# A change to a kernel

A Trainium2 kernel in Tile. Each change is traced through the code before it is run; then its result is given, and at the end why.

## The inputs

From the reference program:

~~~python
D_MODEL = 1024
BATCH = 1
SEQ = 2048
DEPTH = 1
DEC_BATCH = 1
DEC_SEQ = 64
PAST_LEN = 4096
CHUNK = 64
QBLK = 128
SB_HEADS = 8
SB_HEAD_DIM = 128
SB_WIDTH = SB_HEADS * SB_HEAD_DIM
POOL_WINDOWS = (2, 4, 8, 16)
POOL_GROUPS = len(POOL_WINDOWS)
POOL_WIDTH = D_MODEL
POOL_GROUP_DIM = POOL_WIDTH // POOL_GROUPS
POOL_BUF = max(POOL_WINDOWS) - 1
IN_COLS = 4 * SB_WIDTH + 2 * POOL_WIDTH + 2 * D_MODEL
EPS = 1e-6
kernel_name = "stickbreak_pool_gated_hybrid_step"
_drawn_inputs = setup_inputs
def setup_inputs(seed: int = 0) -> dict:
    key = jax.random.key(seed)
    ks = jax.random.split(key, 13)
    f = jnp.float32
    nrm = lambda k, s, sc: jax.random.normal(k, s, f) * sc
    return {
        "x_prompt": nrm(ks[0], (BATCH, SEQ, D_MODEL), 1.0),
        "x_sample": nrm(ks[1], (DEC_BATCH, DEC_SEQ, D_MODEL), 1.0),
        "cache_k": nrm(ks[2], (DEPTH, DEC_BATCH, PAST_LEN, SB_HEADS, SB_HEAD_DIM), 1.0),
        "cache_v": nrm(ks[3], (DEPTH, DEC_BATCH, PAST_LEN, SB_HEADS, SB_HEAD_DIM), 1.0),
        "state_pool": nrm(ks[4], (DEPTH, DEC_BATCH, POOL_BUF, POOL_WIDTH), 1.0),
        "norm_g": 1.0 + nrm(ks[5], (DEPTH, D_MODEL), 0.05),
        "w_in": nrm(ks[6], (DEPTH, D_MODEL, IN_COLS), D_MODEL ** -0.5),
        "w_pool": nrm(ks[7], (DEPTH, POOL_GROUPS, POOL_GROUP_DIM, POOL_GROUP_DIM), POOL_GROUP_DIM ** -0.5),
        "pool_scale": 1.0 + nrm(ks[8], (DEPTH, POOL_WIDTH), 0.1),
        "w_br_a": nrm(ks[9], (DEPTH, SB_WIDTH, D_MODEL), SB_WIDTH ** -0.5),
        "w_br_b": nrm(ks[10], (DEPTH, POOL_WIDTH, D_MODEL), POOL_WIDTH ** -0.5),
        "w_out": nrm(ks[11], (DEPTH, D_MODEL, D_MODEL), D_MODEL ** -0.5),
        "final_g": 1.0 + nrm(ks[12], (D_MODEL,), 0.05),
    }
def setup_inputs(seed=0):
    import zlib
    import numpy as np
    out = dict(_drawn_inputs(seed))
    spreads = {}
    factors = {'cache_k': 5.235}
    for name, (base, spread) in spreads.items():
        noise = np.random.default_rng([zlib.crc32(name.encode()), seed]).standard_normal(out[name].shape)
        drawn = base * np.exp(spread * noise) if base else spread * noise
        out[name] = __import__('jax').numpy.asarray(drawn.astype(out[name].dtype))
    for name, factor in factors.items():
        out[name] = (out[name] * factor).astype(out[name].dtype)
    return out
~~~

## The kernel

This version passes the check below. Parts that the changes do not touch are left out, as marked.

~~~python
from contextlib import ExitStack
import concourse.bass as bass
import concourse.tile as tile
from concourse import bass_utils, mybir
from concourse.masks import make_identity
from concourse._compat import with_exitstack
F32 = mybir.dt.float32
F32R = mybir.dt.float32r
AF = mybir.ActivationFunctionType
ALU = mybir.AluOpType
PSUM = bass.MemoryType.PSUM
DRAM = bass.MemoryType.DRAM
P = 128
D = 1024
KT = D // P
H = 8
DH = 128
SEQ = 2048
DEC = 64
PAST = 4096
RA = SEQ // 2 + DEC
RB = SEQ // 2
R = SEQ + DEC
WINDOWS = (2, 4, 8, 16)
BUF = 15
EPS = 1e-6
SCALE = DH ** -0.5
NEG = -1e30
OFF_Q, OFF_K, OFF_V, OFF_GA, OFF_U, OFF_GB, OFF_M = (i * 1024 for i in range(7))
GROUPS_A = ((0, 512), (512, 256), (768, 320))
GROUPS_B = ((0, 512), (512, 512))
FINE_A = ((0, 256), (256, 256), (512, 256), (768, 320))
FINE_B = ((0, 256), (256, 256), (512, 256), (768, 256))
NR = 352
WFORMS = ("b11", "b21", "t2", "t1", "t3", "b22", "t4")
# ... lines 36 to 42 left out
):
# ... lines 44 to 50 left out
    dram = ctx.enter_context(tc.tile_pool(name="dram", bufs=1, space=DRAM))
    aT_d = dram.tile([D, R], F32, name="aT_d")
    bT_d = dram.tile([D, R], F32, name="bT_d")
    gb_d = dram.tile([D, R], F32, name="gb_d")
    sm_d = dram.tile([2 * D, R], F32, name="sm_d")
    mp_d = dram.tile([D, R], F32, name="mp_d")
    m_d = dram.tile([D, R], F32, name="m_d")
    tw_d = dram.tile([3, 4, D // 2, D // 2], F32, name="tw_d")
    const = ctx.enter_context(tc.tile_pool(name="const", bufs=1))
    ident = const.tile([P, P], F32, name="ident")
    make_identity(nc, ident)
    identr = const.tile([P, P], F32R, name="identr")
    rstd = const.tile([P, 17], F32, name="rstd")
    def split(hi, lo, src, eng=None):
        if eng == "v":
            nc.vector.tensor_copy(hi, src)
        else:
            nc.scalar.copy(hi, src)
        (nc.gpsimd if eng == "g" else nc.vector).tensor_tensor(lo, src, hi.bitcast(F32), op=ALU.subtract)
    def rsqrt_of_mean(out, ss, tmp):
        v = tmp[0]
        nc.vector.tensor_scalar(v, ss, 1.0 / D, EPS, op0=ALU.mult, op1=ALU.add)
        nc.scalar.activation(tmp[1], v, AF.Sqrt)
        nc.vector.reciprocal(out, tmp[1])
        nc.vector.tensor_tensor(tmp[1], out, out, op=ALU.mult)
        nc.vector.tensor_tensor(tmp[1], tmp[1], v, op=ALU.mult)
        nc.vector.tensor_scalar(tmp[1], tmp[1], -0.5, 1.5, op0=ALU.mult, op1=ALU.add)
        nc.vector.tensor_tensor(out, out, tmp[1], op=ALU.mult)
    def row_tile(half, i):
        if half == 0 and i == 8:
            return xs, DEC
        r0 = half * 1024 + i * P
        return xp[r0:r0 + P], P
    clock = [0.0]
    waiting = []
    def mm_ns(n):
        return max(107.0, n * 0.4167)
    def defer(delay, fn):
        waiting.append((clock[0] + delay, fn))
    def settle(final=False):
        for w in [w for w in waiting if final or w[0] <= clock[0]]:
            waiting.remove(w)
            clock[0] += w[1]() or 0.0
    def run(*gens):
        gens = [[g, t, 0.0] for g, t in gens if g is not None]
        while gens:
            g = min(gens, key=lambda x: x[2] / x[1])
            try:
                ns = next(g[0])
                g[2] += ns
                clock[0] += ns
            except StopIteration:
                gens.remove(g)
            settle()
    def chain(*gs):
        for g in gs:
            yield from g
    def take(gen, ns):
        t = 0.0
        while t < ns:
            try:
                d = next(gen)
            except StopIteration:
                return
            t += d
            yield d
    with ExitStack() as front:
        pool = front.enter_context(tc.tile_pool(name="front", bufs=1, side="left"))
        psum = front.enter_context(tc.tile_pool(name="fpsum", bufs=2, space=PSUM))
        sidex = ExitStack()
        side = sidex.enter_context(tc.tile_pool(name="side", bufs=1, side="right"))
        attx = ExitStack()
        attp = attx.enter_context(tc.tile_pool(name="attp", bufs=1, side="right"))
        def stage(name):
            return side.tile([P, 528], F32, name=name, tag="st", bufs=4)
        def outgoing(name):
            return pool.tile([P, 512], F32, name=name, tag="out", bufs=3)
        mask2 = side.tile([P, DEC], F32R, name="mask2")
        ident2 = side.tile([P, DEC], F32, name="ident2")
        pscale = side.tile([P, KT], F32, name="pscale")
        icnt = side.tile([P, 16], F32, name="icnt")
        hist = side.tile([P, KT, BUF], F32, name="hist")
        shist = side.tile([P, KT, BUF], F32, name="shist")
        ss = pool.tile([P, 17], F32, name="ss")
        sq = [pool.tile([P, 17], F32, name=f"sq{i}") for i in range(2)]
        nc.vector.memset(ss, 1.0)
        nc.scalar.activation(sq[0], ss, AF.Sqrt)
        hhi = pool.tile([P, KT, RA], F32R, name="hhi")
        hlo = pool.tile([P, KT, RA], F32R, name="hlo")
        def square_sum(c, b, m, xt):
            jk = attp.tile([P, 528], F32, name="jk", tag="be", bufs=8)
            acc = pool.tile([P, 1], F32, name="acc", tag="acc", bufs=4)
            nc.scalar.activation(jk[0:m, 0:512], xt[0:m, 0:512], AF.Square,
                                 accum_out=ss[0:m, c:c + 1] if b == 0 else acc[0:m])
            if b == 1:
                nc.vector.tensor_tensor(ss[0:m, c:c + 1], ss[0:m, c:c + 1], acc[0:m], op=ALU.add)
        def root(c0, n):
            rsqrt_of_mean(rstd[:, c0:c0 + n], ss[:, c0:c0 + n], [t[:, c0:c0 + n] for t in sq])
        def load_x(half, i, b, t):
            src, m = row_tile(half, i)
            nc.sync.dma_start(t[0:m, 0:512], src[:, b * 512:(b + 1) * 512])
            return m
        def norm_gain():
            g = []
            for b in range(2):
                g.append(attp.tile([P, 528], F32, name="g_bc", tag="be", bufs=8))
                nc.sync.dma_start(g[b][:, 0:512], norm_g[0:1, b * 512:(b + 1) * 512].broadcast_to([P, 512]))
            return g
        def normalise(half, i, b, m, xt, gain):
            c = half * 9 + i
            x = xt[0:m, 0:512]
            if b and c > 1:
                nc.vector.tensor_scalar(x, x, rstd[0:m, c:c + 1], None, op0=ALU.mult)
                nc.gpsimd.tensor_tensor(x, x, gain[b][0:m, 0:512], op=ALU.mult)
            else:
                nc.vector.scalar_tensor_tensor(x, x, rstd[0:m, c:c + 1], gain[b][0:m, 0:512],
                                               op0=ALU.mult, op1=ALU.mult)
        def transposed_h(i, b, m, xt):
            tr = psum.tile([P, 512], F32, name="tr")
            trv = tr.rearrange("p (j r) -> p j r", j=4)
            for j in range(4):
                nc.tensor.transpose(trv[:, j, 0:m], xt[0:m, j * P:(j + 1) * P], ident[0:m, 0:m])
            split(hhi[:, b * 4:b * 4 + 4, i * P:i * P + m], hlo[:, b * 4:b * 4 + 4, i * P:i * P + m],
                  trv[:, :, 0:m])
            return 436.0
        x0 = {}
        gain0 = []
        def prepare_x0(i0, i1):
            for i in range(i0, i1):
                m = DEC if i == 8 else P
                if 4 <= i < 8:
                    both = attp.tile([P, 2, 512], F32, name="xt2", tag="v", bufs=4)
                for b in range(2):
                    if i < 4:
                        xt = attp.tile([P, 512], F32, name="xt", tag=("khi", "klo")[b], bufs=4)
# ... lines 186 to 198 left out
        def build_h0(i0, i1):
            for i in range(i0, i1):
                for b in range(2):
                    yield transposed_h(i, b, DEC if i == 8 else P, x0[i, b])
        def stats1():
            for i in range(8):
                for b in range(2):
                    xt = stage("xs")
                    load_x(1, i, b, xt)
                    square_sum(9 + i, b, P, xt)
                yield 1.0
            root(9, 8)
        def build_h1(i0, i1):
            gain = norm_gain()
            for i in range(i0, i1):
                for b in range(2):
                    xt = attp.tile([P, 528], F32, name="xb", tag="be", bufs=8)
                    load_x(1, i, b, xt)
                    normalise(1, i, b, P, xt, gain)
                    yield transposed_h(i, b, P, xt)
        def load_w(src, kts, width, eng=None):
            whi = pool.tile([P, kts, width], F32R, name="whi", tag="whi", bufs=2)
            wlo = pool.tile([P, kts, width], F32R, name="wlo", tag="wlo", bufs=2)
            sv = src.rearrange("(k p) c -> p k c", p=P)
            step = 512 // width
            for k in range(0, kts, step):
                raw = pool.tile([P, step, width], F32, name="raw", tag="raw", bufs=3)
                nc.sync.dma_start(raw, sv[:, k:k + step, :])
                split(whi[:, k:k + step], wlo[:, k:k + step], raw, eng)
            return whi, wlo
        def proj(groups, slabs, eng=None):
            ws = [load_w(win[:, col:col + P], KT, P, eng) for col, _ in slabs]
            for g, (c0, n) in enumerate(groups):
                for (whi, wlo), (_, evac) in zip(ws, slabs):
                    ps = psum.tile([P, 512], F32, name="pj")
# ... lines 234 to 241 left out
        def groups_of(half):
            return GROUPS_A if half == 0 else GROUPS_B
        def slab_ns(half):
            return 24 * sum(mm_ns(n) for _, n in groups_of(half))
        def gate_evac(half, dst, row, silu):
            def evac(g, c0, n, ps):
                s = outgoing("sgm")
                nc.scalar.activation(s[:, 0:n], ps[:, 0:n], AF.Sigmoid)
                if silu:
                    nc.vector.tensor_tensor(s[:, 0:n], ps[:, 0:n], s[:, 0:n], op=ALU.mult)
                r0 = half * RA + c0
                nc.sync.dma_start(dst[row:row + P, r0:r0 + n], s[:, 0:n])
            return evac
        def merge_gate(half, c):
            return (OFF_M + c * P, gate_evac(half, sm_d, c * P, False))
        def branch_gate(half, c):
            return (OFF_GB + c * P, gate_evac(half, gb_d, c * P, True))
        def pool_group(half, gi):
# ... lines 260 to 262 left out
            wraw = pool.tile([P, 2, 256], F32, name="wraw", tag="raw", bufs=3)
            nc.sync.dma_start(wraw, w_pool[0, gi].rearrange("(k p) c -> p k c", p=P))
            wphi = side.tile([P, 2, 256], F32R, name="wphi")
            wplo = side.tile([P, 2, 256], F32R, name="wplo")
            split(wphi, wplo, wraw)
            def pooled(hi, lo, t0, n, ext, start):
                cur, width = ext, 1
                while width < w:
                    nxt = side.tile([P, 528], F32, name=f"s{2 * width}")
                    c0 = BUF - w + 2 * width
                    nc.vector.tensor_tensor(nxt[:, c0:BUF + n], cur[:, c0:BUF + n],
                                            cur[:, c0 - width:BUF + n - width], op=ALU.add)
                    cur, width = nxt, width * 2
                b0 = w if start else 0
                if start:
                    nc.vector.tensor_tensor(cur[:, BUF:BUF + w], cur[:, BUF:BUF + w], icnt[:, 0:w], op=ALU.mult)
                    nc.vector.tensor_tensor(cur[:, BUF:BUF + w], cur[:, BUF:BUF + w], ext[:, BUF:BUF + w],
                                            op=ALU.subtract)
                res = cur[:, BUF + b0:BUF + n]
                nc.vector.scalar_tensor_tensor(res, res, 1.0 / w, ext[:, BUF + b0:BUF + n],
                                               op0=ALU.mult, op1=ALU.subtract)
                split(hi[:, t0:t0 + n], lo[:, t0:t0 + n], cur[:, BUF:BUF + n])
            def evac_u(s):
                c = gi * 2 + s
                def evac(g, c0, n, ps):
                    hi = side.tile([P, 512], F32R, name="phi", tag="qhi", bufs=3)
                    lo = side.tile([P, 512], F32R, name="plo", tag="qlo", bufs=3)
                    parts[s, g] = (hi, lo)
                    ext = stage("ext")
                    last = g == len(groups) - 1
                    npr = min(n, 1024 - c0)
                    if g == 0 and half == 0:
                        nc.gpsimd.memset(ext[:, 0:BUF], 0.0)
                    else:
                        nc.vector.tensor_copy(ext[:, 0:BUF], hist[:, c, :])
                    nc.scalar.copy(ext[:, BUF:BUF + npr], ps[:, 0:npr])
                    nc.vector.tensor_copy(hist[:, c, :], ext[:, npr:npr + BUF])
                    if half == 1 and last:
                        defer(2500, lambda: tail_out(c, hist[:, c, :], pool_prompt))
                    if npr < n:
# ... lines 303 to 307 left out
                        pooled(hi, lo, npr, DEC, es, False)
                    pooled(hi, lo, 0, npr, ext, half == 0 and g == 0)
                    if s == 1:
                        for t in range(2):
                            row, r0 = (gi * 2 + t) * P, half * RA + c0
                            gates[t, g] = attp.tile([P, 528], F32, name="gbl", tag="be", bufs=8)
# ... lines 314 to 317 left out
            def mapped(g, c0, n, s):
                r0 = half * RA + c0
                c = gi * 2 + s
                pb = psum.tile([P, 512], F32, name="z")
# ... lines 322 to 333 left out
        def tail_out(c, src, dst):
            tr = psum.tile([P, 512], F32, name="tr")
            nc.tensor.transpose(tr[0:BUF, 0:P], src, ident)
            t = side.tile([P, P], F32, name="tl", tag="sgs", bufs=2)
            nc.scalar.copy(t[0:BUF], tr[0:BUF, 0:P])
            nc.sync.dma_start(dst[0, 0, :, c * P:(c + 1) * P], t[0:BUF])
            return 107.0
        def constants():
            nc.vector.tensor_copy(identr, ident)
            mtmp = side.tile([P, P], F32, name="mtmp", tag="sgs", bufs=2)
            nc.gpsimd.memset(mtmp, 0.0)
            nc.gpsimd.affine_select(out=mtmp, in_=mtmp, compare_op=ALU.is_gt, fill=NEG, base=0,
                                    pattern=[[-1, P]], channel_multiplier=1)
            for src, dst in ((mtmp, mask2), (ident, ident2)):
                nc.vector.tensor_copy(dst[0:DEC], src[0:DEC, 0:DEC])
                nc.vector.tensor_copy(dst[DEC:P], src[DEC:P, DEC:P])
            for i in range(16):
                nc.gpsimd.memset(icnt[:, i:i + 1], 1.0 / (i + 1))
        def load_state():
# ... lines 353 to 357 left out
            def turned():
                tr = psum.tile([P, 512], F32, name="tr")
                for c in range(KT):
                    nc.tensor.transpose(tr[:, c * 16:c * 16 + BUF], sts[c // 4][0:BUF, c % 4 * P:(c % 4 + 1) * P],
                                        ident[0:BUF, 0:BUF])
                nc.vector.tensor_copy(shist, tr[:, 0:P].rearrange("p (c b) -> p c b", c=KT)[:, :, 0:BUF])
# ... lines 364 to 367 left out
        sq_d = [dram.tile([P, DEC], F32, name=f"sq_d{i}") for i in range(H)]
        sg_d = [dram.tile([P, DEC], F32, name=f"sg_d{i}") for i in range(H)]
        sk_d = [dram.tile([P, DEC], F32, name=f"sk_d{i}") for i in range(H)]
        sv_d = [dram.tile([DEC, P], F32, name=f"sv_d{i}") for i in range(H)]
        def kchunk():
            return (attp.tile([P, 512], F32R, name="khi", tag="khi", bufs=4),
                    attp.tile([P, 512], F32R, name="klo", tag="klo", bufs=4))
        def vchunk():
            t = attp.tile([P, 2, 512], F32R, name="v", tag="v", bufs=4)
            return t[:, 0], t[:, 1]
        def natural(src, rows, dst):
            tr = psum.tile([P, 512], F32, name="tr")
            nt = (rows + P - 1) // P
            m = min(rows, P)
            for j in range(nt):
                nc.tensor.transpose(tr[0:m, j * P:(j + 1) * P], src[:, j * m:(j + 1) * m], ident)
            nat = outgoing("nat")
            nc.scalar.copy(nat[0:m, 0:nt * P], tr[0:m, 0:nt * P])
            for t in dst:
                nc.sync.dma_start(t.rearrange("(j p) d -> p j d", p=m),
                                    nat[0:m, 0:nt * P].rearrange("p (j d) -> p j d", d=P))
            return nat
        def head_proj(half, hd, fine=False):
# ... lines 391 to 394 left out
            def staged(g, c0, n, ps):
                st = stage("kst")
                nc.scalar.copy(st[:, 0:n], ps[:, 0:n])
                return st, min(n, 1024 - c0), c0 // 512, c0 % 512
            def spill(kind, c, o, src):
                if half == 0:
                    if o == 0:
                        kvd[kind, hd, c] = dram.tile([P, 512], F32, name=f"{kind}d{hd}_{c}")
                    n = src.shape[-1]
                    nc.sync.dma_start(kvd[kind, hd, c][:, o:o + n], src)
# ... lines 405 to 413 left out
                def rows():
                    r0 = half * 1024 + c0
                    natural(st[:, 0:npr], npr, [kp[r0:r0 + npr, hd, :]])
                    if npr < n:
                        natural(st[:, npr:n], DEC, [ksm[:, hd, :]])
                    return n * 0.85
# ... lines 420 to 425 left out
                def rows():
                    r0 = half * 1024 + c0
                    nat = natural(st[:, 0:npr], npr, [vp[r0:r0 + npr, hd, :]])
                    split(vhi[:, o:o + npr], vlo[:, o:o + npr], nat[:, 0:npr], "v")
                    spill("v", c, o, nat[:, 0:npr])
                    if npr < n:
                        natural(st[:, npr:n], DEC, [vsm[:, hd, :], sv_d[hd]])
                    return n * 0.85
                defer(6500 if fine else 2500, rows)
            def evac_q(g, c0, n, ps):
                npr = min(n, 1024 - c0)
                blk, b0 = c0h + c0 // 512, c0 % 512
                if b0 == 0:
                    out["q"][blk] = (side.tile([P, 512], F32R, name="qhi", tag="qhi", bufs=3),
                                     side.tile([P, 512], F32R, name="qlo", tag="qlo", bufs=3))
                qhi, qlo = out["q"][blk]
                split(qhi[:, b0:b0 + npr], qlo[:, b0:b0 + npr], ps[:, 0:npr])
                if npr < n:
                    t = side.tile([P, P], F32, name="qsm", tag="sgs", bufs=2)
                    nc.scalar.copy(t[:, 0:DEC], ps[:, npr:n])
                    nc.sync.dma_start(sq_d[hd], t[:, 0:DEC])
            def evac_g(g, c0, n, ps):
                npr = min(n, 1024 - c0)
                blk, b0 = c0h + c0 // 512, c0 % 512
                if b0 == 0:
                    turn[0] += 1
                    out["g"][blk] = side.tile([P, 528], F32, name="sga", tag=f"s{2 << turn[0] % 4}")
# ... lines 453 to 455 left out
                if npr < n:
                    t = side.tile([P, P], F32, name="gsm", tag="sgs", bufs=2)
# ... lines 458 to 468 left out
        def strictly_causal(t, fill):
            nc.gpsimd.affine_select(out=t, in_=t, compare_op=ALU.is_gt, fill=fill, base=0,
                                    pattern=[[-1, P]], channel_multiplier=1)
        def weights_of_block(z, off, carry, diag=False, be=None):
            if be is None:
                be = attp.tile([P, 528], F32, name="be", tag="be", bufs=8)
            om = attp.tile([P, 513], F32, name="om", tag="om", bufs=3)
            nc.scalar.activation(om[:, off:512], z[:, off:512], AF.Sigmoid, scale=-SCALE)
            nc.scalar.activation(be[:, off:512], z[:, off:512], AF.Sigmoid, scale=SCALE)
            if carry is None:
                nc.gpsimd.memset(om[:, 512:513], 1.0)
            else:
# ... lines 481 to 486 left out
            nxt = attp.tile([P, 1], F32, name="carry", tag="carry", bufs=10)
# ... lines 488 to 490 left out
        def split_weights():
            t = attp.tile([P, 2, 512], F32R, name="a", tag="a", bufs=2)
            return t[:, 0], t[:, 1]
        class Stream:
            def __init__(self, half):
                self.half = half
                self.units = [(hd, qb, c, i) for hd in range(H) for qb in (2 * half + 1, 2 * half)
                              for c in range(qb, -1, -1) for i in range(4)]
                self.n = 0
                self.be = {}
                self.carry = {}
                self.split = {}
                self.att = {}
            def head_ns(self, hd):
                return sum(3 * mm_ns(P * (i + 1)) + (4 - i) * 109 + 3 * mm_ns(P * (4 - i)) if c == qb else 1732.0
                           for h_, qb, c, i in self.units if h_ == hd)
            def scores(self, n):
# ... lines 508 to 510 left out
                for cc in range(2 * self.half - 1, -1, -1):
                    if cc in out["k"]:
                        continue
                    for kind, chunk in (("k", kchunk), ("v", vchunk)):
                        raw = attp.tile([P, 512], F32, name=f"{kind}back", tag=f"{kind}raw", bufs=2)
# ... lines 516 to 522 left out
                z = psum.tile([P, 512], F32, name="z")
# ... lines 524 to 526 left out
                nc.tensor.matmul(z[:, off:512], qlo[:, qs], khi[:, 0:m], start=False, stop=True)
                be, self.carry[i] = weights_of_block(z, off, None if diag else self.carry[i], diag)
                self.be[hd, qb, c, i] = (be, off)
                return 3 * mm_ns(m)
            def transposes(self, n):
                hd, qb, c, j = self.units[n]
                i0 = j if c == qb else 0
                tr = psum.tile([P, 512], F32, name="tr")
                for i in range(i0, 4):
                    be, off = self.be[hd, qb, c, i]
                    nc.tensor.transpose(tr[:, i * P:(i + 1) * P], be[:, off + j * P:off + (j + 1) * P], ident)
                ahi, alo = self.split[n] = split_weights()
                s = slice(i0 * P, 512)
                split(ahi[:, s], alo[:, s], tr[:, s])
                return 109.0 * (4 - i0)
            def products(self, n):
                hd, qb, c, j = self.units[n]
                vhi, vlo = heads[self.half, hd]["v"][c]
                ahi, alo = self.split.pop(n)
                first, last = c == qb and j == 0, c == 0 and j == 3
                if first:
                    self.acc = psum.tile([P, 512], F32, name="att")
# ... lines 549 to 551 left out
                nc.tensor.matmul(self.acc[:, s], vlo[:, js], ahi[:, s], start=False, stop=False)
                nc.tensor.matmul(self.acc[:, s], vhi[:, js], alo[:, s], start=False, stop=last)
                if last:
                    o = outgoing("ao")
                    nc.scalar.copy(o, self.acc)
# ... lines 557 to 560 left out
            def steps(self, hd):
                end = len(self.units)
                while self.n < end + 5 and (hd is None or (self.n < end and self.units[self.n][0] == hd)):
                    n = self.n
                    self.n += 1
                    if n < end:
                        yield self.scores(n)
                    if 0 <= n - 4 < end:
                        yield self.transposes(n - 4)
                    if 0 <= n - 5 < end:
                        yield self.products(n - 5)
        def sample_stream():
            units = [(hp, c) for hp in range(H // 2) for c in range(PAST // 512, -1, -1)]
            NEW = PAST // 512
            st = {}
            qs, gs, accs, carry = {}, {}, {}, {}
            def keys(n):
# ... lines 578 to 580 left out
                if c == NEW:
                    t = attp.tile([P, 2, 2, DEC], F32, name="sin", bufs=1)
# ... lines 583 to 585 left out
                    gs[hp] = attp.tile([P, 2, DEC], F32, name="sgin", bufs=2)
                    for hh in range(2):
                        nc.sync.dma_start(gs[hp][:, hh, :], sg_d[2 * hp + hh])
                    q2 = [attp.tile([P, 2, P], F32R, name=nm, bufs=1) for nm in ("q2", "q2h")]
# ... lines 590 to 601 left out
                for e in range(2):
                    raw = attp.tile([P, 2, 2 * P], F32, name="kraw", bufs=2)
# ... lines 604 to 606 left out
                for hh in range(2):
                    tr = psum.tile([P, 512], F32, name="tr")
# ... lines 609 to 614 left out
            def scores(n):
# ... lines 616 to 622 left out
                be = attp.tile([P, 528], F32, name="be", tag="be", bufs=8)
                for hh in range(2):
                    khi, klo = ks[hh]
                    z = psum.tile([P, 512], F32, name="z")
                    nc.tensor.matmul(z[:, off:512], q2[:, hh, :], khi[:, 0:m], start=True, stop=False)
                    nc.tensor.matmul(z[:, off:512], q2h[:, hh, :], klo[:, 0:m], start=False, stop=not new)
                    if new:
                        nc.tensor.matmul(z[:, off:512], identr, mask2, start=False, stop=True)
                    own = slice(hh * DEC, (hh + 1) * DEC)
                    nc.scalar.copy(be[own, off:512], z[P - DEC - hh * DEC:P - hh * DEC, off:512])
                    nc.vector.tensor_tensor(be[own, off:512], z[own, off:512], be[own, off:512], op=ALU.add)
                be, carry[0] = weights_of_block(be, off, None if new else carry[0], be=be)
                vs = []
                for e in range(1 if new else 2):
                    raw = attp.tile([P, 2, 2 * P], F32, name="vraw", bufs=2)
                    v = attp.tile([P, 2, 2, 2, P], F32R, name="v2", tag="v", bufs=4)
# ... lines 639 to 650 left out
            def transposes(n):
# ... lines 652 to 655 left out
                tr = psum.tile([P, 512], F32, name="tr")
                for j in range(nt):
                    nc.tensor.transpose(tr[0:m, j * P:(j + 1) * P], be[:, off + j * m:off + (j + 1) * m], ident)
                a = attp.tile([P, 4, 2, 2, DEC], F32R, name="a2", tag="a", bufs=2)
# ... lines 660 to 663 left out
            def products(n):
                hp, c = units[n]
                a, vs, m, nt = st.pop(n)
                if c == NEW:
                    accs[0] = psum.tile([P, 512], F32, name="att")
                acc = accs[0]
                for j in range(nt):
                    for hh in range(2):
                        nc.tensor.matmul(acc[:, hh * 256:(hh + 1) * 256],
                                         a[0:m, j, hh].rearrange("p s q -> p (s q)"),
                                         vs[j // 2][0:m, j % 2, hh].rearrange("p s d -> p (s d)"),
                                         start=c == NEW and hh == 0, stop=c == 0 and j == nt - 1 and hh == 1)
                if c == 0:
                    parts = []
                    for hh in range(2):
                        o = side.tile([P, P], F32, name="as", tag="sgs", bufs=2)
                        nc.scalar.copy(o, acc[:, hh * 256:hh * 256 + P])
                        nc.vector.tensor_tensor(o, acc[:, hh * 256 + P:(hh + 1) * 256], o, op=ALU.add)
                        parts.append(o)
                    def done():
                        tr = psum.tile([P, 512], F32, name="tr")
                        for hh in range(2):
                            nc.tensor.matmul(tr[:, hh * DEC:(hh + 1) * DEC], parts[hh], ident2, start=True, stop=True)
                        o2 = outgoing("as2")
                        nc.vector.tensor_tensor(o2[:, 0:P], tr[:, 0:P], gs[hp].rearrange("p h q -> p (h q)"),
                                                op=ALU.mult)
                        for hh in range(2):
                            k = 2 * hp + hh
                            nc.sync.dma_start(aT_d[k * P:(k + 1) * P, 1024:RA], o2[:, hh * DEC:(hh + 1) * DEC])
                        return 109.0
# ... lines 694 to 705 left out
        SAMPLE_NS = 32 * 3070.0 + 4 * 1500.0
        def heads_phase(half, first):
            att = Stream(half)
            pns = 4 * slab_ns(half)
            run((first, pns))
            for hd in range(H - 1):
                run((att.steps(hd), att.head_ns(hd)), (head_proj(half, hd + 1), pns),
                    (stats1(), 8.0) if half == 0 and hd == 2 else (None, 0))
                if half == 0 and hd == 2:
                    load_state()
            settle(True)
            return chain(att.steps(H - 1), att.steps(None)), att.head_ns(H - 1) + 6000.0
        fine_ns = 2 * 24 * mm_ns(256)
        first = head_proj(0, 0, True)
# ... lines 720 to 756 left out
        wright = ctx.enter_context(tc.tile_pool(name="wright", bufs=1, side="right"))
        rform = ctx.enter_context(tc.tile_pool(name="rform", bufs=1, side="right"))
        wpool = {nm: wright for nm in WFORMS[:4]}
        weights = (w_br_a[0], w_br_b[0], w_out[0])
        def kept_tile(name):
            return rform.tile([P, 2, NR], F32, name=name, tag="kept", bufs=4)
        def differences(t):
            return ((0, t["b11"], t["b12"], t["b11"]), (2, t["b12"], t["b22"], t["b12"]),
                    (1, t["b22"], t["b22"], t["b11"]), (3, t["b21"], t["b21"], t["b22"]))
        def weight_sums(i):
            for k in range(4):
                t = {}
                for nm, r, c in (("b11", 0, 0), ("b12", 0, 1), ("b22", 1, 1), ("b21", 1, 0)):
                    t[nm] = kept_tile("ws").rearrange("p a b -> p (a b)")[:, 0:512]
                    nc.gpsimd.dma_start(t[nm], weights[i][r * 512 + k * P:r * 512 + (k + 1) * P, c * 512:(c + 1) * 512])
                for j, out, x, y in differences(t):
                    nc.gpsimd.tensor_tensor(out, x, y, op=ALU.subtract)
                    nc.gpsimd.dma_start(tw_d[i, j, k * P:(k + 1) * P, :], out)
                yield 1.0
        def sums_step(i, k):
            t = {}
            for h in range(2):
                r = h * 512 + k * P
                raw = wright.tile([P, 2, 512], F32, name="wraw", bufs=2)
# ... lines 781 to 783 left out
            def compute():
                for j, out, x, y in differences(t):
                    nc.vector.tensor_tensor(out, x, y, op=ALU.subtract)
                    nc.gpsimd.dma_start(tw_d[i, j, k * P:(k + 1) * P, :], out)
            return compute
        def pinned(ins, pin):
            if pin:
                tc.keep_in_program_order(ins)
        def form_half(i, nm, k, pin=False):
# ... lines 793 to 797 left out
            raw = wright.tile([P, 2, 512], F32, name="wraw", bufs=2)
            pinned(nc.sync.dma_start(raw, src[k * P:(k + 2) * P].rearrange("(k p) c -> p k c", p=P)), pin)
            def halves():
                if k == 0:
                    wf[i, nm] = [wpool[nm].tile([P, 4, 512], F32R, name=f"{nm}{part}") for part in ("hi", "lo")]
                hi, lo = (t[:, k:k + 2] for t in wf[i, nm])
                pinned(nc.scalar.copy(hi, raw), pin)
                pinned(nc.vector.tensor_tensor(lo, raw, hi.bitcast(F32), op=ALU.subtract), pin)
            return halves
        def forms(i, nms, pin=False):
            todo = [(nm, k) for nm in nms for k in (0, 2)]
            ahead = [form_half(i, *h, pin) for h in todo[:2]]
            yield 1.0
            for n in range(len(todo)):
                ahead.pop(0)()
                if n + 2 < len(todo):
                    ahead.append(form_half(i, *todo[n + 2], pin))
                yield 1.0
        def row_form():
            return [rform.tile([P, 4, NR], F32R, name=nm, bufs=2) for nm in ("rhi", "rlo")]
        wf, rf = {}, {}
        def before_closing():
            yield from weight_sums(0)
            yield from weight_sums(1)
            for p in range(2):
                hi, lo = rf[p] = row_form()
                for k in (0, 2):
                    raw = wright.tile([P, 2, 512], F32, name="wraw", bufs=2)
                    src = aT_d[p * 512 + k * P:p * 512 + (k + 2) * P, 0:NR].rearrange("(k p) r -> p k r", p=P)
                    nc.sync.dma_start(raw[:, :, 0:NR], src)
                    split(hi[:, k:k + 2], lo[:, k:k + 2], raw[:, :, 0:NR])
                    yield 1.0
            yield from forms(0, ("b11", "b21", "t1", "t2"), True)
# ... lines 831 to 833 left out
    wleft = ctx.enter_context(tc.tile_pool(name="wleft", bufs=1, side="left"))
    wpool.update((nm, wleft) for nm in WFORMS[4:])
    def product(ps, stat, mov, first, cols, rows):
        for k in range(4):
            nc.tensor.matmul(ps, stat[0][:, k, cols], mov[0][:, k, rows], start=first and k == 0, stop=False,
                             skip_group_check=True)
            nc.tensor.matmul(ps, stat[0][:, k, cols], mov[1][:, k, rows], start=False, stop=False,
                             skip_group_check=True)
            nc.tensor.matmul(ps, stat[1][:, k, cols], mov[0][:, k, rows], start=False, stop=k == 3,
                             skip_group_check=True)
    E = mybir.EngineType
    bpsum = ctx.enter_context(tc.tile_pool(name="bpsum", bufs=2, space=PSUM))
    ahead = {}
    def kept(ps, name):
        t = kept_tile(name)
        if len(ps.shape) == 2:
            t = t.rearrange("p a b -> p (a b)")[0:ps.shape[0], 0:ps.shape[1]]
        nc.scalar.copy(t, ps)
        return t
    pairs = [(half * RA + i * P, half * 1024 + i * P) for half in range(2) for i in range(0, 8, 2)]
    merged, of, s34 = {}, {}, {}
    def fetch(n):
        r0 = pairs[n][0]
        merged[n] = [pool.tile([P, 4, 256], F32, name=nm) for nm in ("mt", "mb")]
        for h in range(2):
            nc.sync.dma_start(merged[n][h], m_d[h * 512:(h + 1) * 512, r0:r0 + 256].rearrange("(k p) r -> p k r", p=P))
    def residual(src, m):
        xt = pool.tile([P, D], F32, name="xo", bufs=4)
        nc.sync.dma_start(xt[0:m], src)
        return xt
    def residuals(n):
        r = pairs[n][1]
        return [residual(xp[r + i * P:r + (i + 1) * P], P) for i in range(2)]
    def blocks(n):
        top, bot = merged[n]
        return top[:, :, 0:P], bot[:, :, 0:P], top[:, :, P:], bot[:, :, P:]
    def group(n, names, srcs):
        hi, lo = (t.rearrange("p a b -> p (a b)")[:, 0:len(names) * 512].rearrange("p (j k c) -> p j k c", k=4, c=P)
                  for t in row_form())
        for j, (nm, src) in enumerate(zip(names, srcs)):
            split(hi[:, j], lo[:, j], src)
            of[n, nm] = (hi[:, j], lo[:, j])
    def out_a(n):
        r11, r12, r21, r22 = blocks(n)
        group(n, ("a11", "a12"), (r11, r12))
    def sum_tile(name):
        t = gates.tile([P, 2, NR], F32, name=name, tag="mp", bufs=3)
        return t.rearrange("p a b -> p (a b)")[:, 0:512].rearrange("p (k c) -> p k c", k=4)
    def out_b(n):
        r11, r12, r21, r22 = blocks(n)
        s1, s2 = sum_tile("s1"), sum_tile("s2")
        s34[n] = [kept_tile(nm).rearrange("p a b -> p (a b)")[:, 0:512].rearrange("p (k c) -> p k c", k=4)
                  for nm in ("s3", "s4")]
        nc.vector.tensor_tensor(s1, r21, r22, op=ALU.add)
        nc.vector.tensor_tensor(s2, s1, r11, op=ALU.subtract)
        group(n, ("s2", "s1"), (s2, s1))
        nc.vector.tensor_tensor(s34[n][0], r11, r21, op=ALU.subtract)
        nc.vector.tensor_tensor(s34[n][1], r12, s2, op=ALU.subtract)
    def out_c(n):
        group(n, ("s3", "s4"), s34.pop(n))
    def out_d(n):
        t = wright.tile([P, 2, 512], F32R, name="a22", tag="wraw", bufs=2)
        of[n, "a22"] = [t[:, j].rearrange("p (k c) -> p k c", k=4) for j in range(2)]
        split(*of[n, "a22"], blocks(n)[3])
    with tc.manual_schedule(engines={E.PE, E.DVE, E.Activation, E.SP}):
        gates = ctx.enter_context(tc.tile_pool(name="gates", bufs=1, side="left"))
        rowx = ExitStack()
        rowp = rowx.enter_context(tc.tile_pool(name="rowp", bufs=1, side="left"))
# ... lines 902 to 905 left out
        def load_rows(s, nm):
            i, t, _ = order[s]
            src = (aT_d, bT_d)[i]
            a, b = int(nm[1]) - 1, int(nm[2]) - 1
            raws[nm] = rowp.tile([P, 4, NR], F32, name=nm)
            r0 = (2 * t + a) * NR
            nc.sync.dma_start(raws[nm], src[b * 512:(b + 1) * 512, r0:r0 + NR].rearrange("(k p) r -> p k r", p=P))
        def sum3():
            raws["s3"] = rowp.tile([P, 4, NR], F32, name="s3")
            nc.vector.tensor_tensor(raws["s3"], raws["r11"], raws["r21"], op=ALU.subtract)
        def sum12():
            nc.vector.tensor_tensor(raws["r21"], raws["r21"], raws["r22"], op=ALU.add)
            nc.vector.tensor_tensor(raws["r11"], raws["r21"], raws["r11"], op=ALU.subtract)
        def sum4():
            nc.vector.tensor_tensor(raws["r12"], raws["r12"], raws["r11"], op=ALU.subtract)
        def make(s):
            if s < len(order):
                rf[s] = row_form()
                split(rf[s][0], rf[s][1], raws[("r11", "r12", "r11", "r21", "s3", "r12", "r22")[order[s][2]]])
        def where(n):
            i, t, a, c = leave[n]
            return i, c, slice((2 * t + a) * NR, (2 * t + a + 1) * NR)
        def load_gate(n):
            if n < len(leave):
                i, c, rs = where(n)
                sgs_[n] = gates.tile([P, 2, NR], F32, name="sg", bufs=5)
                r0 = i * D + c * P
                nc.sync.dma_start(sgs_[n], sm_d[r0:r0 + 2 * P, rs].rearrange("(j p) r -> p j r", p=P))
        def load_other(n):
            if n < len(leave) and leave[n][0]:
                i, c, rs = where(n)
                mps[n] = gates.tile([P, 2, NR], F32, name="mp", bufs=3)
                nc.sync.dma_start(mps[n], mp_d[c * P:(c + 2) * P, rs].rearrange("(j p) r -> p j r", p=P))
        count = [0]
        def emit(src, other, hold=False):
            n = count[0]
            count[0] += 1
            i, c, rs = where(n)
            sg = sgs_.pop(n)
            if other is not None:
                nc.vector.tensor_tensor(other, src, other, op=ALU.add)
                src = other
            nc.vector.tensor_tensor(sg, src, sg, op=ALU.mult)
            def leaves():
                if i:
                    nc.vector.tensor_tensor(sg, sg, mps.pop(n), op=ALU.add)
                nc.gpsimd.dma_start((mp_d, m_d)[i][c * P:(c + 2) * P, rs].rearrange("(j p) r -> p j r", p=P), sg)
                load_other(n + 2)
                load_gate(n + 3)
            if hold:
                return leaves
            leaves()
        when = {}
        for i, base, nms, at in ((0, 2, WFORMS[4:], [5, 6, 7, 8, 9, 10]),
# ... lines 960 to 962 left out
            for h in at:
                when.setdefault(h, []).append(None)
        sums_at = {11 + 4 * k: k for k in range(4)}
        def weights_at(h):
            if h - 2 in sums_at:
                pending.pop()()
            for w in when.get(h, ()):
                if w is not None:
                    wnext[0] = forms(*w)
                next(wnext[0])
            if h in sums_at:
                pending.append(sums_step(2, sums_at[h]))
        pending = []
        wnext = [None]
        for nm in ("r21", "r11", "r22"):
            load_rows(0, nm)
        for n in range(3):
# ... lines 980 to 983 left out
        for s, (i, t, p) in enumerate(order):
            r = rf.pop(s)
            more = s - p + 7 < len(order)
            for cc in range(2):
                if p == 0:
                    xs_[cc] = bpsum.tile([P, 2, 512], F32, name="x")
                elif p in (1, 3):
                    ys_[cc] = bpsum.tile([P, 2, 512], F32, name="y")
# ... lines 992 to 1009 left out
                elif s + 1 < len(order):
                    emit(out, None)
                elif cc == 0:
                    held = emit(out, None, True)
                    out_a(0)
                else:
                    tail = emit(out, None, True)
                    held()
                    out_b(0)
                    tail()
                if cc == 1:
                    make(s + 2)
                    if p == 0:
                        sum4()
                    if more and p == 5:
                        sum3()
                    if more and p == 6:
                        sum12()
                if not more and (p, cc) == (4, 1):
                    rowx.close()
                    pool = ctx.enter_context(tc.tile_pool(name="back", bufs=1, side="left"))
                    fetch(0)
                weights_at(2 * s + cc)
                if more and (p, cc) in ((2, 0), (3, 0), (5, 0), (5, 1)):
                    load_rows(s + 7 - p, {2: "r11", 3: "r21", 5: ("r12", "r22")[cc]}[p])
                if not more and (p, cc) == (5, 1):
                    xts = residuals(0)
        left, right, whole, cols = slice(0, 512), slice(512, 1024), slice(0, 512), slice(0, P)
        g_bc = []
        done = []
        def norm_sums(i):
            xt, m, _ = done[i]
            for b in range(2):
                jk = pool.tile([P, 512], F32, name="bjk")
                nc.scalar.activation(jk[0:m], xt[0:m, b * 512:(b + 1) * 512], AF.Square,
                                     accum_out=acc[b][0:m, i:i + 1])
        def norm_root(n=2, m=P):
            nc.vector.tensor_tensor(acc[0][0:m, 0:n], acc[0][0:m, 0:n], acc[1][0:m, 0:n], op=ALU.add)
            nc.vector.tensor_scalar(acc[2][0:m, 0:n], acc[0][0:m, 0:n], 1.0 / D, EPS, op0=ALU.mult, op1=ALU.add)
            nc.scalar.activation(acc[3][0:m, 0:n], acc[2][0:m, 0:n], AF.Sqrt)
        def norm_scale(n=2, m=P):
# ... lines 1051 to 1053 left out
            nc.vector.tensor_tensor(tmp, tmp, v, op=ALU.mult)
            nc.vector.tensor_scalar(tmp, tmp, -0.5, 1.5, op0=ALU.mult, op1=ALU.add)
            nc.vector.tensor_tensor(out, out, tmp, op=ALU.mult)
            for i in range(n):
# ... lines 1058 to 1063 left out
        def join(xt, bs, ps, other):
            if other is None:
                nc.vector.tensor_tensor(xt[:, bs], ps, xt[:, bs], op=ALU.add)
                return
            nc.vector.tensor_tensor(other, ps, other, op=ALU.add)
            if n:
                nc.vector.tensor_tensor(xt[:, bs], xt[:, bs], other, op=ALU.add)
            else:
                late.append((xt, bs, other))
        def add_late():
            while late:
                xt, bs, other = late.pop(0)
                nc.vector.tensor_tensor(xt[:, bs], xt[:, bs], other, op=ALU.add)
        late = []
        def accumulator(nm):
            return bpsum.tile([P, 2, 512], F32, name=nm)[:, 0]
        for n, (_, r) in enumerate(pairs):
            wo = {nm: wf.get((2, nm)) for nm in WFORMS}
            f = {nm: of.pop((n, nm)) for nm in ("a11", "a12", "s2", "s1")}
            last = n + 1 == len(pairs)
            x = accumulator("x")
            product(x, f["a11"], wo["b11"], True, cols, whole)
            x1 = kept(x, "x1")
            if n:
                norm_sums(1)
            else:
                weights_at(85)
# ... lines 1091 to 1098 left out
            f.update((nm, of.pop((n, nm))) for nm in ("s3", "s4"))
            if not last:
                fetch(n + 1)
            else:
                tail = [pool.tile([P, 4, 256], F32, name=nm) for nm in ("mt", "mb")]
                for h in range(2):
                    src = m_d[h * 512:(h + 1) * 512, 1024:RA].rearrange("(k p) r -> p k r", p=P)
                    nc.sync.dma_start(tail[h][:, :, 0:DEC], src)
            product(x, f["s2"], wo["t2"], False, cols, whole)
            x2 = kept(x, "x2")
            if n:
# ... lines 1110 to 1112 left out
            y = accumulator("y")
            product(y, f["s1"], wo["t1"], True, cols, whole)
            x5 = kept(y, "x5")
            if n == 0:
                weights_at(88)
                out_d(0)
                wo["t4"] = wf[2, "t4"]
                acc = [pool.tile([P, 2], F32, name=f"acc{i}") for i in range(5)]
                for b in range(2):
                    t = gates.tile([P, 2, NR], F32, name="fg_bc", tag="sg", bufs=5)
                    g_bc.append(t.rearrange("p a b -> p (a b)")[:, 0:512])
                    nc.sync.dma_start(g_bc[b], final_g.rearrange("(a d) -> a d", a=1)[:, b * 512:(b + 1) * 512].broadcast_to([P, 512]))
            if n and not last:
                out_a(n + 1)
            if last:
                both = row_form()
                for h in range(2):
# ... lines 1130 to 1132 left out
            join(xts[1], right, x, x5)
            nxt = residuals(n + 1) if not last else [residual(xs, DEC)]
            product(y, f["s4"], wf[2, "b22"], False, cols, whole)
            join(xts[0], right, y, x2)
            if n == 0:
                out_a(1)
            add_late()
            done = [(xts[i], P, yp[r + i * P:r + (i + 1) * P]) for i in range(2)]
            if not last:
                out_b(n + 1)
            product(x, of.pop((n, "a22")), wo["t4"], False, cols, whole)
            norm_sums(0)
            join(xts[1], left, x, None)
            if not last:
                out_d(n + 1)
            xts = nxt
        xt = xts[0]
        norm_sums(1)
        norm_root()
        for b, terms in enumerate((((0, "b11"), (1, "b21")), ((0, "b11"), (0, "t1"), (1, "b22")))):
# ... lines 1153 to 1165 left out
            t = kept(ps[DEC:P], "low")
            nc.vector.tensor_tensor(xt[0:DEC, bs], t, xt[0:DEC, bs], op=ALU.add)
            nc.vector.tensor_tensor(xt[0:DEC, bs], ps[0:DEC], xt[0:DEC, bs], op=ALU.add)
        norm_sums(0)
        norm_root(1, DEC)
        norm_scale(1, DEC)
_INS = ['x_prompt', 'x_sample', 'cache_k', 'cache_v', 'state_pool', 'norm_g', 'w_in', 'w_pool',
        'pool_scale', 'w_br_a', 'w_br_b', 'w_out', 'final_g']
_OUTS = [((1, SEQ, D), 'float32'), ((1, DEC, D), 'float32'),
         ((1, 1, SEQ, H, DH), 'float32'), ((1, 1, SEQ, H, DH), 'float32'), ((1, 1, BUF, D), 'float32'),
         ((1, 1, DEC, H, DH), 'float32'), ((1, 1, DEC, H, DH), 'float32'), ((1, 1, BUF, D), 'float32')]
def kernel(**inputs):
# ... lines 1178 to 1184 left out
    for name in _INS:
        a = _np.ascontiguousarray(inputs[name])
        arrays[f"in_{name}_dram"] = a
        args.append(nc.dram_tensor(f"in_{name}_dram", a.shape, _mybir.dt.from_np(a.dtype), kind="ExternalInput").ap())
    for i, (shape, dtype) in enumerate(_OUTS):
        dt = _mybir.dt.from_np(_np.dtype(dtype))
        args.append(nc.dram_tensor(f"out_{i}_dram", shape, dt, kind="ExternalOutput").ap())
# ... lines 1192 to 1197 left out
~~~

## The check

Each version is built for the chip and then run in the instruction-level simulator with its race detector on. The run must end, and the outputs must be finite and agree with the reference within bounds. A version can fail by a data race, a semaphore race, a deadlock, NaN or inf, wrong values, a read of memory that it has not written, or a refusal by the build. The simulator fills memory that was never written with NaN and refuses most reads of bytes that still belong to an earlier tile. Tile gives a tile its slot at its first write; tiles of one tag take their slots in the order in which the code first writes them, while other ready work may be reordered; a deadlock over slots is found when the kernel is built.

## Change 1, to the kernel above

~~~diff
--- before.py
+++ after.py
@@ -879,14 +879,19 @@
     def sum_tile(name):
         t = gates.tile([P, 2, NR], F32, name=name, tag="mp", bufs=3)
         return t.rearrange("p a b -> p (a b)")[:, 0:512].rearrange("p (k c) -> p k c", k=4)
-    def out_b(n):
+    def out_b(n, held=None, then=None):
         r11, r12, r21, r22 = blocks(n)
-        s1, s2 = sum_tile("s1"), sum_tile("s2")
+        s1 = sum_tile("s1")
+        nc.vector.tensor_tensor(s1, r21, r22, op=ALU.add)
+        if held:
+            held()
+        s2 = sum_tile("s2")
+        nc.vector.tensor_tensor(s2, s1, r11, op=ALU.subtract)
+        group(n, ("s2", "s1"), (s2, s1))
+        if then:
+            then()
         s34[n] = [kept_tile(nm).rearrange("p a b -> p (a b)")[:, 0:512].rearrange("p (k c) -> p k c", k=4)
                   for nm in ("s3", "s4")]
-        nc.vector.tensor_tensor(s1, r21, r22, op=ALU.add)
-        nc.vector.tensor_tensor(s2, s1, r11, op=ALU.subtract)
-        group(n, ("s2", "s1"), (s2, s1))
         nc.vector.tensor_tensor(s34[n][0], r11, r21, op=ALU.subtract)
         nc.vector.tensor_tensor(s34[n][1], r12, s2, op=ALU.subtract)
     def out_c(n):
@@ -1014,8 +1019,7 @@
                     out_a(0)
                 else:
                     tail = emit(out, None, True)
-                    held()
-                    out_b(0)
+                    out_b(0, held)
                     tail()
                 if cc == 1:
                     make(s + 2)
@@ -1084,6 +1088,9 @@
             x = accumulator("x")
             product(x, f["a11"], wo["b11"], True, cols, whole)
             x1 = kept(x, "x1")
+            if n == 1:
+                norm_sums(0)
+                out_d(1)
             if n:
                 norm_sums(1)
             else:
@@ -1136,14 +1143,14 @@
             join(xts[0], right, y, x2)
             if n == 0:
                 out_a(1)
-            add_late()
             done = [(xts[i], P, yp[r + i * P:r + (i + 1) * P]) for i in range(2)]
             if not last:
-                out_b(n + 1)
+                out_b(n + 1, then=add_late)
             product(x, of.pop((n, "a22")), wo["t4"], False, cols, whole)
-            norm_sums(0)
+            if n:
+                norm_sums(0)
             join(xts[1], left, x, None)
-            if not last:
+            if n and not last:
                 out_d(n + 1)
             xts = nxt
         xt = xts[0]
~~~

### Trace

1. Hunks in order.
   - `out_b` gains `held` and `then`. `s1` is allocated and written, then `held()` runs, then `s2`, the split into row forms, `then()`, and the `s3`/`s4` tiles. Tags touched: `mp` (bufs 3), `rhi`/`rlo` (bufs 2), `kept` (bufs 4).
   - At the end of the closing product loop, `held()` moves from before `out_b(0)` to inside it.
   - At `n == 1`, `norm_sums(0)` and `out_d(1)` are added after `x1 = kept(x, "x1")`. Touched: `acc`, `bjk`, `wraw` (bufs 2).
   - `add_late` moves into `out_b(n + 1, then=add_late)`; the closing `norm_sums(0)` and `out_d(n + 1)` are skipped at `n == 0`.
   - No PSUM tile, DRAM tensor or shape is added. Semaphores are Tile's.

2. Slots of tag `mp` at `out_b(0, held)`. Let L be the last emission index. `load_other(n + 2)` sits in `leaves`, after `mps.pop(n)` has been read. So the leaves of L-2 read mp[L-2] and then load mp[L]. Of three slots, mp[L-1] and mp[L] are live and the slot of mp[L-2] has had its last reader.
   - Does `s1`, now written before `held()`, need a slot that only `held()` frees? It takes the slot of mp[L-2]. That tile's leaves ran earlier, because only emissions of the last `s` are held: L-1 at `cc == 0`, L at `cc == 1`.
   - `s2` is a fourth claim. `held()` reads mp[L-1] in `nc.vector.tensor_tensor(sg, sg, mps.pop(n), op=ALU.add)`, and `s2` is first written by the following DVE instruction. Its slot is free by then. `tail()` still has mp[L] in the third slot. The counts are 3 of 3 with no cycle.
   - Had `s2` been written before `held()`, DVE would have waited on its own later instruction. The diff places the call between the two.

3. Does `held()` change anything that `s1` reads? It modifies `sg`, sends it to `m_d`, and its `load_other(n + 2)` and `load_gate(n + 3)` are beyond `len(leave)`. `s1` reads `r21` and `r22` of `merged[0]`, fetched at `(p, cc) == (4, 1)` from columns 0:256. The held store is for the closing row block, whose columns come from `where(n)`. `fetch(0)` is traced before it in both versions, so the relation is unchanged.

4. Names: `held` is bound at `cc == 0` and passed at `cc == 1` of the same trip. `then=add_late` refers to a function defined before the loop. The call `out_b(0, held)` leaves `then` as None.

5. `s34` tiles are requested later in the text. Tile assigns a slot at the first write, and the two writes were already after `group`. Their order among `kept` writers is the same. The operands are SBUF fp32 tiles on DVE, as `s1`, `s2`, `r11`, `r21`, `r12` were.

6. `add_late` at `n == 0`. `join` appends `(xt, bs, other)` to `late`, where `other` is a `kept` tile. The new `s3`/`s4` of pair 1 may need those slots. Is `add_late` still ahead of them? Yes: `then()` stands before `s34[n] = ...`, so each late `kept` tile is read before the first write of `s3`.
   - It does now stand behind the writes of `s1`, `s2` and the split on DVE. Could the split wait on something that needs `add_late`? `group` takes a `rhi`/`rlo` pair. With two buffers and the order `out_a(0)`, `out_b(0)`, `out_c(0)`, `out_a(1)`, `out_b(1)`, the last takes over from `out_c(0)`. The latter's readers end with `product(y, f["s4"], ...)`, printed before `out_a(1)`. That product needs the bank of `y` and weights, neither freed by `add_late`. `out_c`'s call is in left-out lines, but its result is consumed by `f.update` before these products.
   - `s1` and `s2` of pair 1 take `mp` slots whose pair-0 tiles have only earlier readers. No wait leads back.

7. For `n >= 1`, `late` is empty, since `join` adds directly when `n` is nonzero. A middle trip, n = 3, calls `add_late` with nothing to do. At n = 7 `out_b` is not called, and there is nothing left to add. No addition is lost.

8. `norm_sums(0)` for pair 0. It used to run near the end of trip 0; now it runs at `n == 1`, where `done` is still trip 0's list, since `done` is reassigned only late in trip 1. Is `xts[0]` complete? Both its halves go through `late`, emptied by `out_b(1, then=add_late)`; their joins precede both places. The Square then reads final sums, ordered by Tile's dependency on `xt`.
   - `acc[b]` column 0 is written at the new place and column 1 by `norm_sums(1)` right after. The `norm_root` and `norm_scale` calls of the loop body are left out, but the old code wrote column 1 at exactly this spot, so any consumer of both columns must follow it.
   - At the end of trip 1, `if n:` gives `norm_sums(0)` for trip 1's own `done`. Trip 2 adds only column 1. Each pair from 0 to 7 gets column 0 once.
   - The `xo` tag has four buffers. `residuals(2)` in trip 1 follows the added read in text, so its wait for the slot does not hold up that read.

9. `out_d(1)` reads `blocks(1)`, that is `merged[1]`. Tags `mt`/`mb` have one buffer, so is the data still there at trip 1? The next writer is `fetch(2)`, printed after `f.update(...)` in trip 1, later than the added call. The SP load therefore waits for the ACT copy and DVE subtract of `out_d(1)`. Those need only `merged[1]` and a `wraw` slot, neither behind `fetch(2)`.
   - Slots of `wraw`: a22(0) holds one, and its last reader is the final product of trip 0, earlier on PE. The other held a weight raw, read when `t4` was formed, before `out_d(0)`. a22(1) finds a free one. `of[1, "a22"]` is stored before the closing product of trip 1 pops it.
   - `out_d(2)` comes at the end of trip 1 and reuses the other slot; n = 6 gives a22(7), and n = 7 gives none.

10. ACT order in trip 1: copy `x1`, Squares for row 0, high part of a22, Squares for row 1. The `x1` copy waits on PE; the rest waits on earlier DVE joins. The final join of trip 0 on DVE waits on PE's a22(0) product, which is not behind any of these. The low part of a22 on DVE follows the ACT copy. Engines reach these in one common text order, and each waits only on work earlier in it, so no cross-engine cycle forms.

11. Weighing: the riskiest new access is the `s1` write before `held()`, since all three `mp` slots are in play. `leaves` having already consumed mp[L-2] closes it. The second is the late `kept` reads, closed by `then()` standing before `s34`. Arithmetic is unchanged. The forecast is a pass, with left-out loop lines as the residual doubt.

Verdict before the run: it passes the check (chance of passing: 90 in 100).

### Result

The version passed the check.

## Why change 1 passed

A near version deadlocked:

~~~text
DeadlockException: Deadlock detected!
Tile s4_27337 (needed by I-27348, InstTensorTensor from kernel.py::894) is waiting for a slot of tag 'kept' of pool 'rform' (bufs=4); all of that tag's slots are held by s3_27336, x1_27216, x2_27264, x5_27283.
Tile mb_27416 (needed by I-27418, InstDMACopy from kernel.py::859) is waiting for a slot of tag 'mb' (without tag= or offset=, a tile's tag is its name) of pool 'back' (bufs=1); all of that tag's slots are held by mb_27249.
If the tiles on a line above must be live at the same time, raise bufs= for their tag or give some of them another tag.
  line 1198, in kernel: with _tile.TileContext(nc) as tc:
~~~

From that version to this one:

~~~diff
--- before.py
+++ after.py
@@ -880,9 +880,7 @@
         t = gates.tile([P, 2, NR], F32, name=name, tag="mp", bufs=3)
         return t.rearrange("p a b -> p (a b)")[:, 0:512].rearrange("p (k c) -> p k c", k=4)
-    def out_b(n, held=None):
+    def out_b(n, held=None, then=None):
         r11, r12, r21, r22 = blocks(n)
         s1 = sum_tile("s1")
-        s34[n] = [kept_tile(nm).rearrange("p a b -> p (a b)")[:, 0:512].rearrange("p (k c) -> p k c", k=4)
-                  for nm in ("s3", "s4")]
         nc.vector.tensor_tensor(s1, r21, r22, op=ALU.add)
         if held:
@@ -891,4 +889,8 @@
         nc.vector.tensor_tensor(s2, s1, r11, op=ALU.subtract)
         group(n, ("s2", "s1"), (s2, s1))
+        if then:
+            then()
+        s34[n] = [kept_tile(nm).rearrange("p a b -> p (a b)")[:, 0:512].rearrange("p (k c) -> p k c", k=4)
+                  for nm in ("s3", "s4")]
         nc.vector.tensor_tensor(s34[n][0], r11, r21, op=ALU.subtract)
         nc.vector.tensor_tensor(s34[n][1], r12, s2, op=ALU.subtract)
@@ -1144,6 +1146,5 @@
             done = [(xts[i], P, yp[r + i * P:r + (i + 1) * P]) for i in range(2)]
             if not last:
-                out_b(n + 1)
-            add_late()
+                out_b(n + 1, then=add_late)
             product(x, of.pop((n, "a22")), wo["t4"], False, cols, whole)
             if n:
~~~

The place most easily broken is tag `kept`, with `bufs=4`. In trip 0 `join` does not read its `other` tile for good: it appends it to `late`, and only `add_late` releases it. The near version's message lists the four holders as `x1_27216`, `x2_27264`, `x5_27283` and `s3_27336`, so `s4` is a fifth claim.

There `out_b(n + 1)` stood before `add_late()`. Under `tc.manual_schedule` with `E.DVE`, the write of `s4` waited for a slot that only later DVE instructions of `add_late` could free. The other line of the message, `mb_27416` against `mb_27249`, likely follows from it: `fetch(2)` cannot reuse the `mb` tile of `merged[1]` until its readers have run, and the stuck DVE write itself reads that tile as `r12`.

In this version `then()` runs before `nc.vector.tensor_tensor(s34[n][0], r11, r21, op=ALU.subtract)`, so the late tiles are read before `s3` and `s4` are first written. Moving the `s34[n] = ...` lines alone would likely change nothing, since a slot is taken at the first write (not run). The deciding rule, a tile waiting for its tag's held slots, comes from the message and the code. The near version deadlocked while being built, so nothing reached a chip.

The trace in hindsight. Step 6 decided it: "each late `kept` tile is read before the first write of `s3`". It did not count the slots: three late tiles plus `s3` fill all four, leaving none for `s4`.

Step 10 is false in "the rest waits on earlier DVE joins": the high copy of `out_d(1)` reads `blocks(1)[3]`, brought by `fetch(1)` on SP, and takes a `wraw` slot. The absence of a cycle still stands.

Steps 2, 6, 8 and 9 rested partly on left-out lines (the emission branches, the `out_c` call, the `norm_root` and `norm_scale` calls, `form_half`). The pass settles those doubts for the build and the simulator. Step 11 put the `mp` slots first; the near run shows `kept` was the edge.

To carry over. When a change moves deferred reads under a manual engine schedule, count the tag's live tiles at each first write and check that the reads freeing a slot are issued before the write that needs it on the same engine.
